# A change to a kernel

A Trainium2 kernel in Tile. Each change is traced through the code before it is run; then its result is given, and at the end why.

## The inputs

From the reference program:

~~~python
D_MODEL = 2048
BATCH = 1
SEQ = 256
DEPTH = 2
W_CONV = D_MODEL // 2
HEAD_DIM = 64
N_Q_HEADS = (D_MODEL // 2) // HEAD_DIM
N_KV_HEADS = N_Q_HEADS // 4
GQA_GROUP = N_Q_HEADS // N_KV_HEADS
W_ATT = N_Q_HEADS * HEAD_DIM
W_KV = N_KV_HEADS * HEAD_DIM
W_MIX = W_CONV + W_ATT
IN_SPLITS = [W_CONV, W_CONV, W_CONV, W_ATT, W_KV, W_KV, W_ATT]
W_IN = sum(IN_SPLITS)
CONV_WIDTH = 31
CONV_PAD = CONV_WIDTH // 2
WINDOW = 128
BLK = 128
NUM_BUCKETS = 32
MAX_DISTANCE = 128
PLE_DIM = 256
EPS = 1e-6
NEG = -1e30
kernel_name = "hybrid_conv_swa_parallel_encoder"
_drawn_inputs = setup_inputs
def setup_inputs(seed: int = 0) -> dict:
    key = jax.random.key(seed)
    ks = jax.random.split(key, 16)
    f32 = jnp.float32
    nrm = lambda k, shp, s: (jax.random.normal(k, shp, f32) * s)
    return {
        "x": nrm(ks[0], (BATCH, SEQ, D_MODEL), 1.0),
        "p": nrm(ks[1], (DEPTH, BATCH, SEQ, PLE_DIM), 1.0),
        "norm_g": 1.0 + nrm(ks[2], (DEPTH, D_MODEL), 0.02),
        "w_in": nrm(ks[3], (DEPTH, D_MODEL, W_IN), D_MODEL ** -0.5),
        "conv_w": nrm(ks[4], (DEPTH, CONV_WIDTH, W_CONV), CONV_WIDTH ** -0.5),
        "conv_b": nrm(ks[5], (DEPTH, W_CONV), 0.02),
        "cln_g": 1.0 + nrm(ks[6], (DEPTH, W_CONV), 0.02),
        "cln_b": nrm(ks[7], (DEPTH, W_CONV), 0.02),
        "sink": nrm(ks[8], (DEPTH, N_Q_HEADS), 0.5),
        "rel_bias": nrm(ks[9], (NUM_BUCKETS, N_Q_HEADS), 0.5),
        "w_out": nrm(ks[10], (DEPTH, W_MIX, D_MODEL), W_MIX ** -0.5),
        "w_pe": nrm(ks[11], (DEPTH, PLE_DIM, D_MODEL), PLE_DIM ** -0.5),
        "pe_g": 1.0 + nrm(ks[12], (DEPTH, D_MODEL), 0.02),
        "w_pg": nrm(ks[13], (DEPTH, D_MODEL, D_MODEL), D_MODEL ** -0.5),
        "final_g": 1.0 + nrm(ks[14], (D_MODEL,), 0.02),
    }
def setup_inputs(seed=0):
    import zlib
    import numpy as np
    out = dict(_drawn_inputs(seed))
    spreads = {}
    factors = {'norm_g': 6.237,
     'conv_b': 4.911,
     'cln_g': 8.0,
     'cln_b': 8.0,
     'sink': 8.0,
     'pe_g': 23.48,
     'final_g': 7.728}
    for name, (base, spread) in spreads.items():
        noise = np.random.default_rng([zlib.crc32(name.encode()), seed]).standard_normal(out[name].shape)
        drawn = base * np.exp(spread * noise) if base else spread * noise
        out[name] = __import__('jax').numpy.asarray(drawn.astype(out[name].dtype))
    for name, factor in factors.items():
        out[name] = (out[name] * factor).astype(out[name].dtype)
    return out
~~~

## The kernel

This version passes the check below. Lines that stand in the diff are not repeated here, as marked.

~~~python
from contextlib import ExitStack
import numpy as np
import concourse.bass as bass
import concourse.tile as tile
from concourse import mybir
from concourse.masks import make_identity
from concourse._compat import with_exitstack
F32 = mybir.dt.float32
F32R = mybir.dt.float32r
AF = mybir.ActivationFunctionType
ALU = mybir.AluOpType
PSUM = bass.MemoryType.PSUM
DRAM = bass.MemoryType.DRAM
P = 128
D = 2048
S = 256
DEPTH = 2
KT = D // P
W_CONV = 1024
NCT = W_CONV // P
HD = 64
NQ = 16
NKV = 4
W_ATT = NQ * HD
W_KV = NKV * HD
TAPS = 31
PAD = TAPS // 2
PLE = 256
EPS = 1e-6
NEG = -1e30
NUM_BUCKETS = 32
MAX_DISTANCE = 128
WINDOW = 128
NREL = 2 * S - 1
HALF = 1024
OFF_VAL, OFF_GLU, OFF_Z = 0, W_CONV, 2 * W_CONV
OFF_Q = 3 * W_CONV
OFF_K = OFF_Q + W_ATT
OFF_V = OFF_K + W_KV
# ... lines 40 to 45 stand in the diff
def backwards(a):
    (ps, pn), (st, n) = a.ap
    return bass.AP(a.tensor, a.offset + st * (n - 1), [[ps, pn], [-st, n]])
def tile_cols(j):
    return np.arange(j * P, (j + 1) * P)
def weight_halves():
    out = []
# ... lines 53 to 73 stand in the diff
        out.append(("w_out", tile_cols(j), 0, 8))
    for j in range(NB_FIRST, KT):
        out.append(("w_out", tile_cols(j), 8, 8))
        out.append(("w_out", tile_cols(j), 0, 8))
    for j in range(KT):
        std("w_pg", tile_cols(j))
    return out
HALVES = weight_halves()
NHALF = len(HALVES)
NCHUNK = NHALF // 2
PW = 16 + TAPS * NCT + 3 * NCT + 16
PO_G, PO_CW, PO_CB, PO_LG, PO_LB, PO_PE = 0, 16, 16 + TAPS * NCT, 16 + (TAPS + 1) * NCT, 16 + (TAPS + 2) * NCT, 16 + (TAPS + 3) * NCT
# ... lines 86 to 94 stand in the diff
    dram = ctx.enter_context(tc.tile_pool(name="dram", bufs=1, space=DRAM))
    def bigt(name, dt=F32):
# ... lines 97 to 104 stand in the diff
        r = wraw.tile([P, 2, HALF], F32, tag="raw", name=f"raw{c}")
        nc.sync.dma_start(r.rearrange("p a b -> p (a b)"), wst[c])
        raws[c] = r
    def split(h):
        raw = raws[h // 2][:, h % 2, :]
        hi = wspl.tile([P, HALF], F32R, tag="hi", name=f"hi{h}")
        lo = wspl.tile([P, HALF], F32R, tag="lo", name=f"lo{h}")
# ... lines 112 to 148 stand in the diff
    make_identity(nc, ident)
    ones = cst.tile([P, P], F32, name="ones")
    nc.vector.memset(ones, 1.0)
    mhalf = cst.tile([P, 2], F32, name="mhalf")
    nc.vector.memset(mhalf, -0.5)
# ... lines 154 to 174 stand in the diff
        t = wk.tile([P, 2, 3 * P], F32, name=f"bias{i}", tag="bias", bufs=2)
        base = fscr[2 * i:2 * i + 2, :]
# ... lines 177 to 211 stand in the diff
        return a.unsqueeze(1).broadcast_to([P, 2, S])
    def mm3(o, wh, wl, xh, xl, start, stop):
        nc.tensor.matmul(o, wh, xh, start=start, stop=False, skip_group_check=True)
        nc.tensor.matmul(o, wh, xl, start=False, stop=False, skip_group_check=True)
        nc.tensor.matmul(o, wl, xh, start=False, stop=stop, skip_group_check=True)
# ... lines 217 to 232 stand in the diff
            step(b[:, x, :], X, x == 0, False)
            step(b[:, x, :], X, False, True)
        return b
# ... lines 236 to 274 stand in the diff
                if s == 0:
                    continue
                lo_, hi_ = max(0, -s), min(S, S - s)
# ... lines 278 to 300 stand in the diff
            Cursor.h += 1
            hi, lo = (x.rearrange("p (k c) -> p k c", k=4) for x in get(n))
            for kk in range(4):
                k = 4 * q + kk
                for b in range(2):
                    xh, xl = (hg[x][k // 8][:, k % 8, b * P:(b + 1) * P] for x in range(2))
                    o = vb[b][:, 0, :]
                    nc.tensor.matmul(o, xh, hi[:, kk, :], start=(k == 0), stop=False)
                    nc.tensor.matmul(o, xl, hi[:, kk, :], start=False, stop=False)
                    nc.tensor.matmul(o, xh, lo[:, kk, :], start=False, stop=(k == KT - 1))
# ... lines 311 to 368 stand in the diff
                for hh in range(2):
# ... lines 370 to 392 stand in the diff
            for t in range(NCT):
                nc.tensor.matmul(mb[:, 0, :], ones, acc[:, t, :], start=(t == 0), stop=(t == NCT - 1))
            mu = wk.tile([P, S], F32, name="mu", tag="mu", bufs=1)
# ... lines 396 to 479 stand in the diff
                resid(j - 1, ob[j // 2])
        for j in range(NB_FIRST, KT, 2):
            b = bank(f"o{l}_{j}")
            for x in range(2):
# ... lines 484 to 521 stand in the diff
    ret = (rel > 0).astype(np.int32) * half
    n = np.abs(rel)
    max_exact = half // 2
    large = max_exact + (np.log(np.maximum(n, 1) / max_exact) / np.log(MAX_DISTANCE / max_exact)
                         * (half - max_exact)).astype(np.int32)
    large = np.minimum(large, half - 1)
    return ret + np.where(n < max_exact, n, large), n <= WINDOW
def band_onehot():
    b, band = buckets()
    m = np.zeros((NUM_BUCKETS + 1, NREL), np.float32)
    m[np.where(band, b, NUM_BUCKETS), np.arange(NREL)] = -1.0
    return np.ascontiguousarray(m[:, ::-1])
def rows(v):
    return np.asarray(v).reshape(-1, P).T
def pack(inputs):
    x, p = (np.asarray(inputs[k]) for k in ("x", "p"))
    W = {k: np.asarray(inputs[k]) for k in ("w_in", "w_out", "w_pg", "w_pe")}
    perm = np.concatenate([np.arange(W_CONV)] + [W_CONV + head_cols(i) for i in range(8)])
    W["w_out"] = W["w_out"][:, perm, :]
    wst = np.empty((DEPTH * NCHUNK, P, 2, HALF), np.float32)
    for l in range(DEPTH):
        for n, (name, cols, k0, nk) in enumerate(HALVES):
            w = W[name][l]
            if name == "w_pe":
                w = w[:, cols * 512:(cols + 1) * 512].reshape(2, P, 4, P).transpose(1, 2, 0, 3)
            else:
                w = w[k0 * P:(k0 + nk) * P][:, cols].reshape(nk, P, len(cols)).transpose(1, 0, 2)
            c = l * NHALF + n
            wst[c // 2, :, c % 2, :] = w.reshape(P, HALF)
    heads = np.array(PAIRS).reshape(-1)
    par = []
    for l in range(DEPTH):
        cw = np.asarray(inputs["conv_w"])[l].reshape(TAPS, NCT, P).transpose(2, 1, 0).reshape(P, -1)
        par += [rows(inputs["norm_g"][l]), cw, rows(inputs["conv_b"][l]), rows(inputs["cln_g"][l]),
                rows(inputs["cln_b"][l]), rows(inputs["pe_g"][l])]
    par.append(rows(inputs["final_g"]))
    return {
        "xT": np.ascontiguousarray(x[0].T.reshape(KT, P, S).transpose(1, 0, 2)),
        "pT": np.ascontiguousarray(p[:, 0].transpose(0, 2, 1).reshape(DEPTH, 2, P, S).transpose(0, 2, 1, 3)),
        "wst": wst.reshape(DEPTH * NCHUNK, P, 2 * HALF),
        "par": np.ascontiguousarray(np.concatenate(par, axis=1)),
        "relb": np.ascontiguousarray(np.asarray(inputs["rel_bias"])[:, heads]),
        "sinkp": np.ascontiguousarray(np.asarray(inputs["sink"])[:, heads].reshape(-1)),
        "onehot": band_onehot(),
    }
def kernel(**inputs):
    import concourse.bacc as _bacc
    from concourse.bass_utils import run_bass_kernel_spmd as _run
    nc = _bacc.Bacc("TRN2", target_bir_lowering=False, num_devices=1)
    arrays, args = {}, []
    for name, a in pack(inputs).items():
        arrays[f"in_{name}"] = a
        args.append(nc.dram_tensor(f"in_{name}", a.shape, mybir.dt.from_np(a.dtype), kind="ExternalInput").ap())
    args.append(nc.dram_tensor("out_t", (P, KT, S), F32, kind="ExternalOutput").ap())
    with tile.TileContext(nc) as tc:
        trunk_kernel(tc, *args)
    r = _run(nc, [arrays], core_ids=[0])
    o = np.asarray(r.results[0]["out_t"])
    return np.ascontiguousarray(o.transpose(2, 1, 0).reshape(1, S, D))
~~~

## The check

Each version is built for the chip and then run in the instruction-level simulator with its race detector on. The run must end, and the outputs must be finite and agree with the reference within bounds. A version can fail by a data race, a semaphore race, a deadlock, NaN or inf, wrong values, a read of memory that it has not written, or a refusal by the build. The simulator fills memory that was never written with NaN and refuses most reads of bytes that still belong to an earlier tile. Tile gives a tile its slot at its first write; tiles of one tag take their slots in the order in which the code first writes them, while other ready work may be reordered; a deadlock over slots is found when the kernel is built.

## Change 1, to the kernel above

~~~diff
--- before.py
+++ after.py
@@ -40,6 +40,11 @@
 OFF_BZ = OFF_V + W_KV
 PAIRS = [(8 * t + i, 8 * t + 4 + i) for t in range(2) for i in range(4)]
 NB_FIRST = 14
+NSPL = 5
+MAN = 'DVE,PE,Activation'
+NWARM = 4
+QQ = ((5, 6), (2, 3))
+FIRST_TILES = [(0, 1)] + [(t,) for t in range(2, NCT)]
 def head_cols(i):
     a, b = PAIRS[i]
     return np.concatenate([np.arange(a * HD, (a + 1) * HD), np.arange(b * HD, (b + 1) * HD)])
@@ -53,21 +58,23 @@
     def std(name, cols):
         out.append((name, cols, 0, 8))
         out.append((name, cols, 8, 8))
-    for t in range(NCT):
-        std("w_in", OFF_VAL + tile_cols(t))
-        std("w_in", OFF_GLU + tile_cols(t))
+    for q in range(4):
+        out.append(("w_pe", q, 0, 2))
+    for ts in FIRST_TILES:
+        for k0 in (0, 8):
+            for t in ts:
+                for off in (OFF_VAL, OFF_GLU):
+                    out.append(("w_in", off + tile_cols(t), k0, 8))
     for t in range(2):
         std("w_in", OFF_K + tile_cols(t))
     for q in range(4):
         out.append(("w_in", OFF_V + np.arange(W_KV), 4 * q, 4))
-    for i in range(8):
-        std("w_in", OFF_BZ + head_cols(i))
-    for i in range(8):
-        std("w_in", OFF_Q + head_cols(i))
+    for i in range(0, 8, 2):
+        for off in (OFF_BZ, OFF_Q):
+            for x in range(2):
+                std("w_in", off + head_cols(i + x))
     for t in range(NCT):
         std("w_in", OFF_Z + tile_cols(t))
-    for q in range(4):
-        out.append(("w_pe", q, 0, 2))
     for j in range(NB_FIRST):
         out.append(("w_out", tile_cols(j), 8, 8))
     for j in range(NB_FIRST):
@@ -86,9 +93,12 @@
 @with_exitstack
 def trunk_kernel(ctx: ExitStack, tc: tile.TileContext, xT, pT, wst, par, relb, sinkp, onehot, out):
     nc = tc.nc
-    big = ctx.enter_context(tc.tile_pool(name="big", bufs=12))
+    ET = mybir.EngineType
+    if MAN:
+        ctx.enter_context(tc.manual_schedule(engines={getattr(ET, x) for x in MAN.split(",")}))
+    big = ctx.enter_context(tc.tile_pool(name="big", bufs=10))
     wraw = ctx.enter_context(tc.tile_pool(name="wraw", bufs=3))
-    wspl = ctx.enter_context(tc.tile_pool(name="wspl", bufs=4))
+    wspl = ctx.enter_context(tc.tile_pool(name="wspl", bufs=NSPL))
     cst = ctx.enter_context(tc.tile_pool(name="cst", bufs=1))
     wk = ctx.enter_context(tc.tile_pool(name="wk", bufs=2))
     ps = ctx.enter_context(tc.tile_pool(name="ps", bufs=8, space=PSUM))
@@ -97,8 +107,8 @@
         return big.tile([P, 8, S], dt, tag="big", name=name)
     def bank(name):
         return ps.tile([P, 2, S], F32, tag="ps", name=name)
-    LD, LS = 3, 3
-    state = {"raw": -1, "spl": -1}
+    LD, LS = 3, NSPL - 1
+    state = {"raw": -1, "spl": 3, "credit": 0.0}
     raws, spl = {}, {}
     TOT = NHALF * DEPTH
     def load(c):
@@ -112,37 +122,82 @@
         nc.scalar.copy(hi, raw)
         nc.vector.tensor_sub(lo, raw, hi.bitcast(F32))
         spl[h] = (hi, lo)
-    def get(h):
-        while state["spl"] < min(h + LS, TOT - 1):
+    def ahead(h):
+        while state["spl"] < min(h, TOT - 1):
             n = state["spl"] + 1
             while state["raw"] < min(n // 2 + LD - 1, TOT // 2 - 1):
                 state["raw"] += 1
                 load(state["raw"])
-            split(n)
+            if HALVES[n % NHALF][0] != "w_pe":
+                split(n)
             state["spl"] = n
+    def get(h):
+        r = h % NHALF
+        if r < 12:
+            ahead(h + (r | 1) + 2 - r)
+        else:
+            ahead(h - r + NHALF + 5 if r + LS >= NHALF else h + LS)
         return spl.pop(h)
     conv_q, side = [], []
-    def pump(taps=4):
-        while taps > 0 and conv_q:
+    RATES = (3.3, 2.6, 3.3)
+    def pump(taps=None):
+        taps = RATES[(Cursor.h % NHALF > 4 + 32 + 8 + 12) + (Cursor.h % NHALF > 4 + 32 + 8 + 32 + 4)] if taps is None else taps
+        state["credit"] += taps
+        while state["credit"] >= 1 and conv_q:
+            g = conv_q.pop(0)
             try:
-                next(conv_q[0])
-                taps -= 1
+                next(g)
+                state["credit"] -= 1
+                conv_q.insert(1, g)
             except StopIteration:
-                conv_q.pop(0)
+                pass
+        if not conv_q:
+            state["credit"] = 0.0
         for g in list(side):
             try:
                 next(g)
             except StopIteration:
                 side.remove(g)
+    def later(f, *args):
+        def g():
+            f(*args)
+            return
+            yield
+        side.append(g())
+    def wait(n):
+        for _ in range(n):
+            yield
     def drain():
         while conv_q or side:
             pump(64)
+    zeros = wk.tile([P, S], F32, name="zeros", tag="sq", bufs=3)
+    nc.vector.memset(zeros, 0.0)
+    wb = bank("warm")
+    for _ in range(NWARM):
+        nc.tensor.matmul(wb[:, 0, :], zeros[:, 0:P], zeros, start=True, stop=True)
+    def load_p(l):
+        pf = wk.tile([P, 2, S], F32, name=f"p{l}", tag="v", bufs=1)
+        (nc.sync if l == 0 else nc.gpsimd).dma_start(pf, pT[l])
+        return pf
+    def load_half(c, x):
+        if x == 0:
+            raws[c] = wraw.tile([P, 2, HALF], F32, tag="raw", name=f"raw{c}")
+        nc.sync.dma_start(raws[c][:, x, :], wst[c, :, x * HALF:(x + 1) * HALF])
+    def load_x(k):
+        nc.sync.dma_start(h[k // 8][:, k % 8:k % 8 + 4, :], xT[:, k:k + 4, :])
     h = [bigt(f"x{i}") for i in range(2)]
-    for i in range(2):
-        for q in range(2):
-            nc.scalar.dma_start(h[i][:, 4 * q:4 * q + 4, :], xT[:, 8 * i + 4 * q:8 * i + 4 * q + 4, :])
+    pf = load_p(0)
+    load_half(0, 0)
+    load_x(0)
+    load_half(0, 1)
+    load_x(4)
+    load_half(1, 0)
+    load_x(8)
+    load_x(12)
+    load_half(1, 1)
+    state["raw"] = 1
     pars = cst.tile([P, DEPTH * PW + 16], F32, name="pars")
-    nc.scalar.dma_start(pars, par)
+    nc.sync.dma_start(pars, par)
     def pcol(l, o):
         return pars[:, l * PW + o:l * PW + o + 1]
     ident = cst.tile([P, P], F32, name="ident")
@@ -154,21 +209,22 @@
     relt = cst.tile([NUM_BUCKETS + 1, NQ], F32, name="relt")
     nc.vector.memset(relt[NUM_BUCKETS:NUM_BUCKETS + 1, :], NEG)
     nc.gpsimd.dma_start(relt[0:NUM_BUCKETS, :], relb)
-    oh = wk.tile([NUM_BUCKETS + 1, NREL], F32, name="oh", tag="sq")
+    oh = wk.tile([NUM_BUCKETS + 1, NREL], F32, name="oh", tag="sq", bufs=3)
     nc.gpsimd.dma_start(oh, onehot)
     sinkt = cst.tile([P, DEPTH * NQ], F32, name="sinkt")
     nc.gpsimd.dma_start(sinkt, sinkp.partition_broadcast(P))
     nsink = cst.tile([P, DEPTH * NQ], F32, name="nsink")
-    nc.vector.tensor_scalar(nsink, sinkt, -1.0, None, ALU.mult)
     kpad = [[cst.tile([P, 2, S], F32R, name=f"kpad{t}{x}") for x in "hl"] for t in range(2)]
     for t in range(2):
         for k in kpad[t]:
             nc.gpsimd.memset(k.bitcast(F32), 0.0)
     fscr = dram.tile([NQ, 512], F32, name="fscr")
+    hscr = dram.tile([P, KT, S], F32, name="hscr")
     def bias_prep():
+        nc.vector.tensor_scalar(nsink, sinkt, -1.0, None, ALU.mult)
         b = bank("fps").rearrange("p a b -> p (a b)")
         nc.tensor.matmul(b[0:NQ, 0:NREL], relt, oh, start=True, stop=True)
-        fs = wk.tile([NQ, NREL], F32, name="fs", tag="sq")
+        fs = wk.tile([NQ, NREL], F32, name="fs", tag="sq", bufs=3)
         nc.vector.tensor_copy(fs, b[0:NQ, 0:NREL])
         nc.gpsimd.dma_start(fscr[:, 0:NREL], fs)
     def load_bias(i):
@@ -177,35 +233,39 @@
         src = bass.AP(base.tensor, base.offset, [[1, P], [512, 2], [1, 3 * P]])
         nc.gpsimd.dma_start(t, src)
         return t
-    def rstd(acc_halves, dim, name, bcast=True):
-        res = {}
-        def run():
-            c = bank(name + "c")
-            n = len(acc_halves)
-            for b in range(2):
-                for x, a in enumerate(acc_halves):
-                    nc.tensor.matmul(c[:, 0, b:b + 1], a[:, b * P:(b + 1) * P], ones[:, 0:1],
-                                     start=(x == 0 and b == 0), stop=(x == n - 1), skip_group_check=True)
-            v = wk.tile([P, 2], F32, name=name + "v", tag="rv")
-            nc.vector.tensor_scalar(v, c[:, 0, 0:2], 1.0 / dim, EPS, ALU.mult, ALU.add)
-            col = wk.tile([P, 2], F32, name=name + "col", tag="rcol")
-            nc.gpsimd.tensor_tensor(col, v, mhalf, ALU.pow)
-            res["col"] = col
-            dg = wk.tile([P, 2, P], F32, name=name + "dg", tag="rdg", bufs=1)
-            for b in range(2):
-                nc.vector.tensor_scalar(dg[:, b, :], ident, col[:, b:b + 1], None, ALU.mult)
-            yield
-            bb = bank(name + "b")
-            nc.tensor.matmul(bb[:, 0, :], ones, dg.rearrange("p a b -> p (a b)"), start=True, stop=True)
-            rb = wk.tile([P, S], F32, name=name + "rb", tag="rb")
-            nc.scalar.copy(rb, bb[:, 0, :])
-            res["b"] = rb
-        return run(), res
+    def rstd_col(parts, dim, name):
+        c = bank(name + "c")
+        for b in range(2):
+            for x, a in enumerate(parts):
+                nc.tensor.matmul(c[:, 0, b:b + 1], a[:, b * P:(b + 1) * P], ones[:, 0:1],
+                                 start=(x == 0 and b == 0), stop=(x == len(parts) - 1), skip_group_check=True)
+        v = wk.tile([P, 2], F32, name=name + "v", tag="rv")
+        nc.vector.tensor_scalar(v, c[:, 0, 0:2], 1.0 / dim, EPS, ALU.mult, ALU.add)
+        col = wk.tile([P, 2], F32, name=name + "col", tag="rcol")
+        nc.gpsimd.tensor_tensor(col, v, mhalf, ALU.pow)
+        dg = wk.tile([P, 2, P], F32, name=name + "dg", tag="rdg", bufs=1)
+        for b in range(2):
+            nc.vector.tensor_scalar(dg[:, b, :], ident, col[:, b:b + 1], None, ALU.mult)
+        return dg
+    def rstd_row(dg, name, tag="rb", copy=True):
+        bb = bank(name + "b")
+        nc.tensor.matmul(bb[:, 0, :], ones, dg.rearrange("p a b -> p (a b)"), start=True, stop=True)
+        if not copy:
+            return bb[:, 0, :]
+        rb = wk.tile([P, S], F32, name=name + "rb", tag=tag, bufs=1)
+        nc.scalar.copy(rb, bb[:, 0, :])
+        return rb
+    def fold(a):
+        t = wk.tile([P, S], F32, name="fold", tag="sg")
+        nc.vector.tensor_add(t, a[:, 0, :], a[:, 1, :])
+        return t
+    def halves_of(a):
+        return [a[:, 0, :], a[:, 1, :]]
     def square_acc(acc, src, first, eng=None):
         if first:
             nc.scalar.activation(acc, src, AF.Square)
             return
-        sq = wk.tile([P, 2, S], F32, name="sq", tag="sq")
+        sq = wk.tile([P, 2, S], F32, name="sq", tag="sq", bufs=3)
         nc.scalar.activation(sq, src, AF.Square)
         (eng or nc.gpsimd).tensor_add(acc, acc, sq)
     def bcast2(a):
@@ -217,16 +277,20 @@
     class Cursor:
         h = 0
     def step(o, X, start, stop):
-        n = Cursor.h
-        Cursor.h += 1
-        name, _, k0, nk = HALVES[n % NHALF]
-        hi, lo = get(n)
-        hi, lo = (a.rearrange("p (k c) -> p k c", k=nk) for a in (hi, lo))
+        steps([o], X, [start], stop)
+    def steps(os, X, starts, stop):
+        parts = []
+        for _ in os:
+            name, _, k0, nk = HALVES[Cursor.h % NHALF]
+            parts.append([a.rearrange("p (k c) -> p k c", k=nk) for a in get(Cursor.h)])
+            Cursor.h += 1
         for kk in range(nk):
             k = k0 + kk
-            mm3(o, hi[:, kk, :], lo[:, kk, :], X[0][k // 8][:, k % 8, :], X[1][k // 8][:, k % 8, :],
-                start and kk == 0, stop and kk == nk - 1)
-        pump()
+            for o, (hi, lo), start in zip(os, parts, starts):
+                mm3(o, hi[:, kk, :], lo[:, kk, :], X[0][k // 8][:, k % 8, :], X[1][k // 8][:, k % 8, :],
+                    start and kk == 0, stop and kk == nk - 1)
+        for _ in os:
+            pump()
     def pair(X, name):
         b = bank(name)
         for x in range(2):
@@ -236,39 +300,83 @@
     def hilo(hi, lo, src):
         nc.scalar.copy(hi, src)
         nc.vector.tensor_sub(lo, src, hi.bitcast(F32))
-    hg = ([bigt(f"hgh{i}", F32R) for i in range(2)], [bigt(f"hgl{i}", F32R) for i in range(2)])
     hacc = wk.tile([P, 2, S], F32, name="hacc", tag="hacc")
-    def scaled(l, k0, HG):
-        for k in (k0, k0 + 1):
-            g = pcol(l, PO_G + k) if l < DEPTH else pars[:, DEPTH * PW + k:DEPTH * PW + k + 1]
-            s, a, b = h[k // 8][:, k % 8, :], HG[0][k // 8][:, k % 8, :], HG[1][k // 8][:, k % 8, :]
-            nc.scalar.activation(a, s, AF.Copy, scale=g)
-            nc.vector.scalar_tensor_tensor(b, s, g, a.bitcast(F32), ALU.mult, ALU.subtract)
-    get_first = True
-    for k in range(0, KT, 2):
-        scaled(0, k, hg)
-    def x_stats():
-        for k in range(0, KT, 2):
-            square_acc(hacc, h[k // 8][:, k % 8:k % 8 + 2, :], k == 0)
-            if k % 4 == 2:
+    for l in range(DEPTH):
+        e = [bigt(f"e{l}_{i}") for i in range(2)]
+        eacc = wk.tile([P, 2, S], F32, name="eacc", tag="hacc")
+        hg = ([], [])
+        rbs, subs = [], []
+        def operand(k, l=l, h=h, hg=hg):
+            i, kk = k // 8, k % 8
+            if kk == 0:
+                hg[0].append(bigt(f"hgh{l}_{i}", F32R))
+                hg[1].append(bigt(f"hgl{l}_{i}", F32R))
+            rb = rbs[0]
+            s = wk.tile([P, 2, S], F32, name="hn", tag="u", bufs=3)
+            for x in range(2):
+                nc.vector.scalar_tensor_tensor(s[:, x, :], h[i][:, kk + x, :], pcol(l, PO_G + k + x), rb,
+                                               ALU.mult, ALU.mult)
+            hi, lo = (x[i][:, kk:kk + 2, :] for x in hg)
+            nc.scalar.copy(hi, s)
+            return lambda: nc.vector.tensor_sub(lo, s, hi.bitcast(F32))
+        def operands(k, n):
+            for k in range(k, k + 2 * n, 2):
+                subs.append(operand(k))
+                if len(subs) > 1:
+                    subs.pop(0)()
+        for q in range(4):
+            n = Cursor.h
+            Cursor.h += 1
+            raw = raws[n // 2][:, n % 2, :].rearrange("p (j k c) -> p j k c", j=4, k=2)
+            for jj in range(0, 4, 2):
+                j = 4 * q + jj
+                b = bank("e")
+                for x in range(2):
+                    for k in range(2):
+                        nc.tensor.matmul(b[:, x, :], raw[:, jj + x, k, :], pf[:, k, :], start=x == 0 and k == 0,
+                                         stop=k == 1, skip_group_check=True)
+                if l == 0 and j // 2 < 4:
+                    for k in (4 * (j // 2), 4 * (j // 2) + 2):
+                        square_acc(hacc, h[k // 8][:, k % 8:k % 8 + 2, :], k == 0, nc.vector)
+                if l == 0 and j // 2 == 4:
+                    hsum = fold(hacc)
+                if j // 2 == QQ[l][0]:
+                    dg = rstd_col([hsum], D, f"rh{l}")
+                    ahead(Cursor.h - 1 - q + 5)
+                if j // 2 == QQ[l][1]:
+                    rbs.append(rstd_row(dg, f"rh{l}", copy=False))
+                if QQ[l][1] <= j // 2 <= QQ[l][1] + 1:
+                    operands(4 * (j // 2 - QQ[l][1]), 2)
+                nc.scalar.copy(e[j // 8][:, j % 8:j % 8 + 2, :], b)
+            pump()
+        ahead(Cursor.h + 3)
+        hsrc = xT if l == 0 else hscr
+        def embed(l=l, eacc=eacc, e=e):
+            if l == 0:
+                yield from wait(3)
+                bias_prep()
+            for j in range(0, KT, 2):
+                yield from wait(2)
+                square_acc(eacc, e[j // 8][:, j % 8:j % 8 + 2, :], j == 0)
+            yield from wait(3)
+            dg = rstd_col(halves_of(eacc), D, f"re{l}")
+            yield from wait(2)
+            eb = rstd_row(dg, f"re{l}", "reb")
+            yield from wait(50)
+            while not state["enorm"]:
                 yield
-    for l in range(DEPTH):
+            for j in range(KT):
+                d = e[j // 8][:, j % 8, :]
+                nc.vector.scalar_tensor_tensor(d, d, pcol(l, PO_PE + j), eb, ALU.mult, ALU.mult)
+                yield
+        state["enorm"] = False
+        engen = embed()
+        side.append(engen)
         a = bigt(f"a{l}")
         acc = bigt(f"acc{l}")
-        zb = None
-        rgen, rres = rstd([hacc[:, 0, :], hacc[:, 1, :]], D, f"rh{l}")
-        def stats(l=l, rgen=rgen):
-            if l == 0:
-                yield from x_stats()
-                bias_prep()
-                yield
-            yield
-            yield from rgen
-        sgen = stats()
-        side.append(sgen)
         def conv(t, l=l, a=a, acc=acc):
             w = lambda k: pcol(l, PO_CW + t * TAPS + k)
-            nc.vector.tensor_scalar(acc[:, t, :], a[:, t, :], w(PAD), pcol(l, PO_CB + t), ALU.mult, ALU.add)
+            nc.scalar.activation(acc[:, t, :], a[:, t, :], AF.Identity, bias=pcol(l, PO_CB + t), scale=w(PAD))
             yield
             for k in range(TAPS):
                 s = k - PAD
@@ -278,23 +386,32 @@
                 nc.vector.scalar_tensor_tensor(acc[:, t, lo_:hi_], a[:, t, lo_ + s:hi_ + s], w(k),
                                                acc[:, t, lo_:hi_], ALU.mult, ALU.add)
                 yield
-        for t in range(NCT):
-            b = pair(hg, f"ag{l}_{t}")
-            while "b" not in rres:
-                next(sgen, None)
-            u = wk.tile([P, 2, S], F32, name=f"u{l}_{t}", tag="u")
-            nc.vector.tensor_mul(u, b, bcast2(rres["b"]))
-            nc.scalar.activation(u[:, 1, :], u[:, 1, :], AF.Sigmoid)
-            nc.vector.tensor_mul(a[:, t, :], u[:, 0, :], u[:, 1, :])
+        def glu(t, b):
+            u = wk.tile([P, S], F32, name=f"u{l}_{t}", tag="sg")
+            nc.scalar.activation(u, b[:, 1, :], AF.Sigmoid)
+            nc.vector.tensor_mul(a[:, t, :], b[:, 0, :], u)
             conv_q.append(conv(t))
-        rb = rres["b"]
+        for ts in FIRST_TILES:
+            bs = [bank(f"ag{l}_{t}") for t in ts]
+            for n in range(2):
+                for t, b in zip(ts, bs):
+                    if len(ts) > 1:
+                        steps([b[:, 0, :], b[:, 1, :]], hg, [n == 0, False], n == 1)
+                        if n == 0:
+                            operands(8 + 4 * t, 2)
+                            if t == 1:
+                                subs.pop(0)()
+                    else:
+                        for x in range(2):
+                            step(b[:, x, :], hg, n == 0 and x == 0, n == 1)
+                    if n == 1:
+                        glu(t, b)
         b = pair(hg, f"k{l}")
-        kf = wk.tile([P, 2, S], F32, name=f"kf{l}", tag="u")
-        nc.vector.tensor_mul(kf, b, bcast2(rb))
-        for t in range(2):
-            for hh in range(2):
-                r = slice(hh * HD, (hh + 1) * HD)
-                hilo(kpad[t][0][r, hh, :], kpad[t][1][r, hh, :], kf[r, t, :])
+        quads = [(t, hh, slice(hh * HD, (hh + 1) * HD)) for t in range(2) for hh in range(2)]
+        for t, hh, r in quads:
+            nc.scalar.copy(kpad[t][0][r, hh, :], b[r, t, :])
+        for t, hh, r in quads:
+            nc.vector.tensor_sub(kpad[t][1][r, hh, :], b[r, t, :], kpad[t][0][r, hh, :].bitcast(F32))
         vb = [bank(f"v{l}_{b}") for b in range(2)]
         for q in range(4):
             n = Cursor.h
@@ -311,58 +428,57 @@
             pump()
         v = wk.tile([P, 2, W_KV], F32, name=f"v{l}", tag="v", bufs=1)
         for b in range(2):
-            nc.scalar.activation(v[:, b, :], vb[b][:, 0, :], AF.Copy, scale=rres["col"][:, b:b + 1])
+            nc.scalar.copy(v[:, b, :], vb[b][:, 0, :])
         zb = bigt(f"zb{l}")
-        for i in range(0, 8, 2):
-            b = pair(hg, f"zb{l}_{i}")
-            nc.vector.tensor_mul(zb[:, i:i + 2, :], b, bcast2(rb))
-            nc.scalar.activation(zb[:, i:i + 2, :], zb[:, i:i + 2, :], AF.Silu)
-        yb = (bigt(f"ybh{l}", F32R), bigt(f"ybl{l}", F32R))
-        def attention(i, qh, ql, l=l, v=v, zb=zb, yb=yb):
+        def attention(i, qh, ql, after, l=l, v=v, zb=zb):
             t = i // 4
+            yield from wait(after)
             bias = load_bias(i)
             yield
-            s = [None, None]
             nm = wk.tile([P, 2, 2], F32, name="nm", tag="nm")
             den = wk.tile([P, 2, 2], F32, name="den", tag="den")
+            es = wk.tile([P, 2, 2], F32, name="es", tag="es")
+            sk = sinkt[:, l * NQ + 2 * i:l * NQ + 2 * i + 2].unsqueeze(1).broadcast_to([P, 2, 2])
+            each = [(b, hh) for b in range(2) for hh in range(2)]
+            o = []
             for b in range(2):
-                o = bank("sc")
-                of = o.rearrange("p a b -> p (a b)")
+                o.append(bank("sc"))
+                of = o[b].rearrange("p a b -> p (a b)")
                 qs = slice(b * P, (b + 1) * P)
                 kh, kl = (x.rearrange("p a b -> p (a b)") for x in kpad[t])
                 nc.tensor.matmul(of, qh[:, qs], kh, start=True, stop=False)
                 nc.tensor.matmul(of, ql[:, qs], kh, start=False, stop=False)
                 nc.tensor.matmul(of, qh[:, qs], kl, start=False, stop=True)
-                s[b] = wk.tile([P, 2, S], F32, name="s", tag="s")
-                for hh in range(2):
-                    c = l * NQ + 2 * i + hh
-                    nc.vector.tensor_tensor_reduce(
-                        out=s[b][:, hh, :], in0=o[:, hh, :], in1=backwards(bias[:, hh, b * P:b * P + S]),
-                        scale=1.0, scalar=nsink[:, c:c + 1], op0=ALU.add, op1=ALU.min,
-                        accum_out=nm[:, b, hh:hh + 1])
-                for hh in range(2):
-                    nc.scalar.activation(s[b][:, hh, :], s[b][:, hh, :], AF.Exp, bias=nm[:, b, hh:hh + 1],
-                                         scale=-1.0, accum_out=den[:, b, hh:hh + 1])
-            yield
-            es = wk.tile([P, 2, 2], F32, name="es", tag="es")
-            sk = sinkt[:, l * NQ + 2 * i:l * NQ + 2 * i + 2].unsqueeze(1).broadcast_to([P, 2, 2])
+            yield
+            s = [wk.tile([P, 2, S], F32, name="s", tag="s", bufs=4) for b in range(2)]
+            for b, hh in each:
+                c = l * NQ + 2 * i + hh
+                nc.vector.tensor_tensor_reduce(
+                    out=s[b][:, hh, :], in0=o[b][:, hh, :], in1=backwards(bias[:, hh, b * P:b * P + S]),
+                    scale=1.0, scalar=nsink[:, c:c + 1], op0=ALU.add, op1=ALU.min,
+                    accum_out=nm[:, b, hh:hh + 1])
             nc.vector.tensor_add(es, nm, sk)
+            yield
+            for b, hh in each:
+                nc.scalar.activation(s[b][:, hh, :], s[b][:, hh, :], AF.Exp, bias=nm[:, b, hh:hh + 1],
+                                     scale=-1.0, accum_out=den[:, b, hh:hh + 1])
             nc.scalar.activation(es, es, AF.Exp)
+            yield
             nc.vector.tensor_add(den, den, es)
             nc.vector.reciprocal(den, den)
-            for b in range(2):
-                for hh in range(2):
-                    nc.scalar.activation(s[b][:, hh, :], s[b][:, hh, :], AF.Copy, scale=den[:, b, hh:hh + 1])
-            yield
-            pt = []
+            yield
+            for b, hh in each:
+                nc.scalar.activation(s[b][:, hh, :], s[b][:, hh, :], AF.Copy, scale=den[:, b, hh:hh + 1])
+            yield
+            o = [bank("pt") for hh in range(2)]
             for hh in range(2):
-                o = bank("pt")
                 for b in range(2):
                     for kt in range(2):
-                        nc.tensor.transpose(o[:, kt, b * P:(b + 1) * P], s[b][:, hh, kt * P:(kt + 1) * P], ident)
-                x = wk.tile([P, 2, S], F32, name="ptt", tag="ptt")
-                nc.scalar.copy(x, o)
-                pt.append(x)
+                        nc.tensor.transpose(o[hh][:, kt, b * P:(b + 1) * P], s[b][:, hh, kt * P:(kt + 1) * P], ident)
+            yield
+            pt = [wk.tile([P, 2, S], F32, name="ptt", tag="ptt") for hh in range(2)]
+            for hh in range(2):
+                nc.scalar.copy(pt[hh], o[hh])
             yield
             o = bank("av")
             for kt in range(2):
@@ -370,23 +486,22 @@
                     g = 2 * t + hh
                     nc.tensor.matmul(o[hh * HD:(hh + 1) * HD, 0, :], v[:, kt, g * HD:(g + 1) * HD], pt[hh][:, kt, :],
                                      start=(kt == 0), stop=(kt == 1))
-            yf = wk.tile([P, S], F32, name="yf", tag="yf", bufs=1)
-            nc.vector.tensor_mul(yf, o[:, 0, :], zb[:, i, :])
-            hilo(yb[0][:, i, :], yb[1][:, i, :], yf)
+            yield
+            nc.vector.tensor_mul(zb[:, i, :], o[:, 0, :], zb[:, i, :])
         for i in range(0, 8, 2):
+            b = pair(hg, f"zb{l}_{i}")
+            nc.scalar.activation(zb[:, i:i + 2, :], b, AF.Silu)
             b = pair(hg, f"q{l}_{i}")
-            qf = wk.tile([P, 2, S], F32, name="qf", tag="u")
-            nc.vector.scalar_tensor_tensor(qf, b, -(HD ** -0.5), bcast2(rb), ALU.mult, ALU.mult)
             qh = wk.tile([P, 2, S], F32R, name="qh", tag="qh")
             ql = wk.tile([P, 2, S], F32R, name="ql", tag="ql")
-            hilo(qh, ql, qf)
+            nc.scalar.mul(qh, b, -(HD ** -0.5))
+            nc.vector.scalar_tensor_tensor(ql, b, -(HD ** -0.5), qh.bitcast(F32), ALU.mult, ALU.subtract)
             for x in range(2):
-                side.append(attention(i + x, qh[:, x, :], ql[:, x, :]))
+                side.append(attention(i + x, qh[:, x, :], ql[:, x, :], 4 * x))
         za = bigt(f"za{l}")
         for t in range(0, NCT, 2):
             b = pair(hg, f"za{l}_{t}")
-            nc.vector.tensor_mul(za[:, t:t + 2, :], b, bcast2(rb))
-            nc.scalar.activation(za[:, t:t + 2, :], za[:, t:t + 2, :], AF.Silu)
+            nc.scalar.activation(za[:, t:t + 2, :], b, AF.Silu)
         ya = (bigt(f"yah{l}", F32R), bigt(f"yal{l}", F32R))
         def lnorm(l=l, acc=acc, za=za, ya=ya):
             mb = bank("mean")
@@ -396,84 +511,74 @@
             nc.scalar.mul(mu, mb[:, 0, :], 1.0 / W_CONV)
             yield
             vacc = wk.tile([P, 2, S], F32, name="vacc", tag="hacc")
-            for t in range(0, NCT, 2):
-                nc.vector.tensor_sub(acc[:, t:t + 2, :], acc[:, t:t + 2, :], bcast2(mu))
-                square_acc(vacc, acc[:, t:t + 2, :], t == 0)
-            yield
-            g, r = rstd([vacc[:, 0, :], vacc[:, 1, :]], W_CONV, "rv")
-            yield from g
-            yield
-            for t in range(0, NCT, 2):
-                q = acc[:, t:t + 2, :]
-                nc.vector.tensor_mul(q, q, bcast2(r["b"]))
-                for x in range(2):
-                    nc.scalar.activation(acc[:, t + x, :], acc[:, t + x, :], AF.Silu, bias=pcol(l, PO_LB + t + x),
-                                         scale=pcol(l, PO_LG + t + x))
-                nc.vector.tensor_mul(q, q, za[:, t:t + 2, :])
-                hilo(ya[0][:, t:t + 2, :], ya[1][:, t:t + 2, :], q)
-                if t % 4 == 2:
+            q = [acc[:, t:t + 2, :] for t in range(0, NCT, 2)]
+            for t in range(4):
+                nc.vector.tensor_sub(q[t], q[t], bcast2(mu))
+                square_acc(vacc, q[t], t == 0, nc.vector)
+                if t % 2:
                     yield
+            yield
+            dg = rstd_col(halves_of(vacc), W_CONV, f"rv{l}")
+            yield
+            yield
+            rb = rstd_row(dg, f"rv{l}")
+            yield
+            for n in range(7):
+                if n < 4:
+                    nc.vector.tensor_mul(q[n], q[n], bcast2(rb))
+                    for x in range(2):
+                        t = 2 * n + x
+                        nc.scalar.activation(acc[:, t, :], acc[:, t, :], AF.Silu, bias=pcol(l, PO_LB + t),
+                                             scale=pcol(l, PO_LG + t))
+                if 0 <= n - 1 < 4:
+                    t = n - 1
+                    nc.vector.tensor_mul(q[t], q[t], za[:, 2 * t:2 * t + 2, :])
+                    nc.scalar.copy(ya[0][:, 2 * t:2 * t + 2, :], q[t])
+                if 0 <= n - 2 < 4:
+                    t = n - 2
+                    nc.vector.tensor_sub(ya[1][:, 2 * t:2 * t + 2, :], q[t], ya[0][:, 2 * t:2 * t + 2, :].bitcast(F32))
+                yield
         while conv_q:
             try:
                 next(conv_q[0])
             except StopIteration:
                 conv_q.pop(0)
+        while any(g.__name__ == "attention" for g in side):
+            pump(0)
+        yb = (bigt(f"ybh{l}", F32R), bigt(f"ybl{l}", F32R))
+        for i in range(0, 8, 2):
+            hilo(yb[0][:, i:i + 2, :], yb[1][:, i:i + 2, :], zb[:, i:i + 2, :])
         lgen = lnorm()
+        next(lgen)
         side.append(lgen)
-        e = [bigt(f"e{l}_{i}") for i in range(2)]
-        pf = wk.tile([P, 2, S], F32, name="pf", tag="u")
-        nc.gpsimd.dma_start(pf, pT[l])
-        ph = wk.tile([P, 2, S], F32R, name="ph", tag="qh")
-        pl = wk.tile([P, 2, S], F32R, name="pl", tag="ql")
-        hilo(ph, pl, pf)
-        eacc = wk.tile([P, 2, S], F32, name="eacc", tag="hacc")
-        for q in range(4):
-            n = Cursor.h
-            Cursor.h += 1
-            hi, lo = (x.rearrange("p (j k c) -> p j k c", j=4, k=2) for x in get(n))
-            for jj in range(0, 4, 2):
-                b = bank("e")
-                for x in range(2):
-                    for k in range(2):
-                        mm3(b[:, x, :], hi[:, jj + x, k, :], lo[:, jj + x, k, :], ph[:, k, :], pl[:, k, :],
-                            x == 0 and k == 0, k == 1)
-                j = 4 * q + jj
-                d = e[j // 8][:, j % 8:j % 8 + 2, :]
-                nc.scalar.copy(d, b)
-                square_acc(eacc, d, j == 0)
-            pump()
-        egen, eres = rstd([eacc[:, 0, :], eacc[:, 1, :]], D, f"re{l}")
-        def enorm(l=l, e=e, egen=egen, eres=eres):
-            yield
-            yield from egen
-            yield
-            for j in range(KT):
-                d = e[j // 8][:, j % 8, :]
-                nc.vector.scalar_tensor_tensor(d, d, pcol(l, PO_PE + j), eres["b"], ALU.mult, ALU.mult)
-                if j % 2:
-                    yield
-        side.append(enorm())
         Y = ([ya[0], yb[0]], [ya[1], yb[1]])
-        h1 = ([None, None], [None, None])
         ob = [bank(f"o{l}_{j}") for j in range(NB_FIRST // 2)]
         for j in range(NB_FIRST):
-            if j == 0:
-                while any(True for g in side if g.__name__ == "attention"):
-                    pump(0)
             step(ob[j // 2][:, j % 2, :], Y, j % 2 == 0, False)
-        if l == 1:
-            pass
-        hN = h
-        def resid(j, b):
-            i = j // 8
-            if h1[0][i] is None:
-                h1[0][i] = bigt(f"h1h{l}_{i}", F32R)
-                h1[1][i] = bigt(f"h1l{l}_{i}", F32R)
-            d = hN[i][:, j % 8:j % 8 + 2, :]
-            nc.vector.tensor_add(d, b, d)
-            hilo(h1[0][i][:, j % 8:j % 8 + 2, :], h1[1][i][:, j % 8:j % 8 + 2, :], d)
         while lgen in side:
             pump(0)
+        h1 = ([], [])
+        def load_h(j):
+            t = wk.tile([P, 2, S], F32, name="hx", tag="u", bufs=3)
+            nc.gpsimd.dma_start(t, hsrc[:, j:j + 2, :])
+            return t
+        hx = [load_h(j) for j in (0, 2)]
+        def resid(j, b, h1=h1, l=l):
+            if j + 4 < KT:
+                hx.append(load_h(j + 4))
+            i = j // 8
+            if i == len(h1[0]):
+                h1[0].append(bigt(f"h1h{l}_{i}", F32R))
+                h1[1].append(bigt(f"h1l{l}_{i}", F32R))
+            d = hx.pop(0)
+            nc.vector.tensor_add(d, b, d)
+            hi, lo = (x[i][:, j % 8:j % 8 + 2, :] for x in h1)
+            nc.scalar.copy(hi, d)
+            sub = lambda: nc.vector.tensor_sub(lo, d, hi.bitcast(F32))
+            if j < KT - 2:
+                later(sub)
+            else:
+                sub()
         for j in range(NB_FIRST):
             step(ob[j // 2][:, j % 2, :], Y, False, True)
             if j % 2:
@@ -484,38 +589,51 @@
                 step(b[:, x, :], Y, x == 0, False)
                 step(b[:, x, :], Y, False, True)
             resid(j, b)
-        drain()
         hacc = wk.tile([P, 2, S], F32, name="hacc", tag="hacc")
         last = l == DEPTH - 1
-        nhg = ([bigt(f"nhgh{l}_{i}", F32 if last else F32R) for i in range(2)],
-               None if last else [bigt(f"nhgl{l}_{i}", F32R) for i in range(2)])
+        og = []
+        if not last:
+            pf = load_p(l + 1)
+        def gate(j, b):
+            i, jj = j // 8, j % 8
+            hh, hl = (x[i][:, jj:jj + 2, :].bitcast(F32) for x in h1)
+            hs = wk.tile([P, 2, S], F32, name="hs", tag="u", bufs=3)
+            nc.vector.tensor_add(hs, hh, hl)
+            sg = wk.tile([P, 2, S], F32, name="sg", tag="sq", bufs=3)
+            nc.scalar.activation(sg, b, AF.Sigmoid)
+            d = e[i][:, jj:jj + 2, :]
+            nc.vector.tensor_mul(d, d, sg)
+            nc.vector.tensor_add(d, d, hs)
+            if j < KT - 2:
+                square_acc(hacc, d, j == 0)
+            else:
+                sq = wk.tile([P, 2, S], F32, name="sq", tag="sq", bufs=3)
+                nc.scalar.activation(sq, d, AF.Square)
+                sq = fold(sq)
+                nc.vector.tensor_add(hsum, hsum, sq)
+            if last:
+                if jj == 0:
+                    og.append(bigt(f"og{i}"))
+                for x in range(2):
+                    nc.scalar.activation(og[i][:, jj + x, :], e[i][:, jj + x, :], AF.Copy,
+                                         scale=pars[:, DEPTH * PW + j + x:DEPTH * PW + j + x + 1])
+            elif jj == 6:
+                nc.gpsimd.dma_start(hscr[:, 8 * i:8 * i + 8, :], e[i])
+        state["enorm"] = True
+        next(engen)
+        next(engen)
         for j in range(0, KT, 2):
             b = pair(h1, f"g{l}_{j}")
-            sg = wk.tile([P, 2, S], F32, name="sg", tag="u")
-            nc.scalar.activation(sg, b, AF.Sigmoid)
-            i, jj = j // 8, j % 8
-            nc.vector.tensor_mul(sg, sg, e[i][:, jj:jj + 2, :])
-            d = h[i][:, jj:jj + 2, :]
-            nc.vector.tensor_add(d, d, sg)
-            square_acc(hacc, d, j == 0)
-            if last:
-                for x in range(2):
-                    nc.scalar.activation(nhg[0][i][:, jj + x, :], h[i][:, jj + x, :], AF.Copy,
-                                         scale=pars[:, DEPTH * PW + j + x:DEPTH * PW + j + x + 1])
-            else:
-                scaled(l + 1, j, nhg)
+            if j == KT - 2:
+                hsum = fold(hacc)
+            gate(j, b)
         drain()
-        hg = nhg
-    fgen, fres = rstd([hacc[:, 0, :], hacc[:, 1, :]], D, "rf")
-    for _ in fgen:
-        pass
-    for q in range(4):
-        for x in range(0, 4, 2):
-            j = 4 * q + x
-            d = hg[0][j // 8][:, j % 8:j % 8 + 2, :]
-            nc.vector.tensor_mul(d, d, bcast2(fres["b"]))
-        j = 4 * q
-        nc.sync.dma_start(out[:, j:j + 4, :], hg[0][j // 8][:, j % 8:j % 8 + 4, :])
+        h = e
+    rb = rstd_row(rstd_col([hsum], D, "rf"), "rf", copy=False)
+    for j in range(0, KT, 2):
+        d = og[j // 8][:, j % 8:j % 8 + 2, :]
+        nc.vector.tensor_mul(d, d, bcast2(rb))
+        nc.sync.dma_start(out[:, j:j + 2, :], d)
 def buckets():
     rel = np.arange(-(S - 1), S)
     half = NUM_BUCKETS // 2
~~~

### Trace

1. The diff in order, without judgement.
- Constants and `HALVES`: `w_pe` moves to the front; tiles 0 and 1 of `w_in` are interleaved by `k0`; BZ and Q alternate.
- Pools: `manual_schedule` for DVE, PE and Activation; `big` 12 to 10; `wspl` 4 to 5.
- `ahead`/`get`: new prefetch distances; `w_pe` halves are not split.
- `pump`, `later`, `wait`: a credit scheme for the convolutions and delayed side work.
- Start: a warm-up bank, `load_p`, `load_half`, `load_x`, all on sync. `hscr` is a new DRAM tile; tag "sq" gets 3 slots.
- `rstd_col`/`rstd_row`, `fold`, `steps`.
- `operand`/`operands` with the list `subs`: normalised hi/lo tiles `hgh`, `hgl` under tag "big".
- Embedding matmuls on raw F32; `embed`, `glu`, the `kpad` writes, attention in stages, `lnorm`, `resid` with `load_h`, `gate`, and the tail.

2. Half count: 4 (w_pe) + 32 + 4 + 4 + 32 + 16 + 32 + 32 = 156. This is even, so `raws[n // 2]` and `n % 2` stay aligned in layer 1, whose w_pe halves are 156 to 159. `pack` uses the same list, so order and data agree.

3. Raw chunks, 3 slots. Chunks 0 and 1 are loaded by hand and `state["raw"] = 1`. At `j // 2 == 5` (q=2), `ahead(Cursor.h - 1 - q + 5)` asks for half 5: n=4 gives `n // 2 + 2` = 4, so chunks 2, 3, 4 are issued. Chunk 4 takes chunk 1's slot and waits for PE reads at q=2 and 3, while splits 4 and 5 need only chunk 2. Splits 6 and 7 read chunk 3, in chunk 0's slot, whose readers ended with q=1. No cycle here.

4. Split slots, 5. At `get(6)` the target is 9; half 9 replaces half 4, whose matmuls are already in program order. At `get(12)` the target is 16, replacing half 11, also read by then. At r=152 the target is 161: half 160 replaces 151 and half 161 replaces 152. ACT waits for the matmuls of 152, which need only earlier splits. That order can proceed.

5. Big slots, 10. x0, x1, e0, e1, four `hg`, `a`, `acc` make ten. `zb` and `za` take x0 and x1 once the operands are made. `ya` and `yb` take the `hg` slots after the last `za` pair. The first two `h1` tiles take `a` and `zb`; the other two take `acc` and `za` after `lnorm`. It fits.

6. Who writes `hgl{l}_0` before its first read? `operand(k)` issues the scaling and `nc.scalar.copy(hi, s)`, but returns the low part as a closure: `return lambda: nc.vector.tensor_sub(lo, s, hi.bitcast(F32))`. Only a call of that closure writes `lo`. `operands` runs `subs.append(operand(k))` and then `if len(subs) > 1: subs.pop(0)()`, so it always leaves one closure pending.

7. Run for l=0, `QQ[0] = (5, 6)`.
- `j // 2 == 6`: `operands(0, 2)`. k=0 appended; k=2 appended, sub 0 runs. Pending: 2.
- `j // 2 == 7`: `operands(4, 2)`. k=4 appended, sub 2 runs; k=6 appended, sub 4 runs. Pending: 6.

The q loop ends there. `hgl0_0` has columns 0 to 5 written; columns 6 and 7 are not.

8. Does anything flush it before the first `steps`? After the loop come `ahead(Cursor.h + 3)` (weight splits), the definition of `embed` and `side.append(engen)`, `bigt` for `a` and `acc`, then the definitions of `conv` and `glu`. The lines left out there sit inside `conv`, next to `if s == 0: continue`. During the q loop `pump()` had empty `conv_q` and `side`. None of these touches `subs`.

9. First trip of `for ts in FIRST_TILES`: ts=(0, 1), n=0, t=0, `steps([b[:, 0, :], b[:, 1, :]], hg, [True, False], False)`. Both halves have k0=0, nk=8, so kk runs 0 to 7. At kk=6, `mm3` gets `X[1][0][:, 6, :]` as `xl`, and `nc.tensor.matmul(o, wh, xl, ...)` reads it; kk=7 reads `[:, 7, :]`. Only after this call comes `operands(8 + 4 * t, 2)`, whose k=8 append finally pops the sub of k=6. The write follows the read in the traced program.

10. Could reordering cure it? PE and DVE are both manually scheduled, and dependencies are taken from the traced accesses: the matmul has no earlier writer to wait for, and the later `tensor_sub` becomes a write-after-read behind it. So PE reads the unwritten columns every time. In layer 0 `hgl0_0` is about the sixth tile of "big" with ten slots, so its slot is fresh and holds the NaN fill.

11. Is the last closure the same trouble? At t=1 `operands(12, 2)` is followed by `subs.pop(0)()`, which writes k=14 before the n=1 trips read k 8 to 15. That end is closed; only k=6 is late. Layer 1 with `QQ[1] = (2, 3)` again leaves k=6 pending, with the same read.

12. Operand rules elsewhere. `scalar_tensor_tensor` with `rb` in PSUM has `h` in SBUF; `glu`, `kpad`, `ql` and the last `tensor_mul` each take one PSUM tensor. The Trainium skill's PSUM page allows a VectorE instruction one PSUM tensor input, which these keep. GpSimd touches no PSUM in `rstd_col`: `v` and `mhalf` are SBUF.

13. `hscr` is written by gpsimd DMAs from `e[i]` at `jj == 6` and read by `load_h` in layer 1. The two accesses share one DRAM tile, so a tracked dependency orders them. `load_p(1)` reuses tag "v" after layer 0's attention. Neither comes before step 9.

14. Ranking: the read in step 9 is certain on every schedule and occurs in the first `w_in` matmuls. The expected failure is a read of never-written SBUF, columns 6 and 7 of `hgl0_0`. Its NaN would also spread to every value accumulated in those banks, but the unwritten read itself comes first.

Verdict before the run: it reads memory that it has not written, or goes out of bounds (chance of passing: 4 in 100).

### Result

The version read memory that it had not written, or went out of bounds.

~~~text
RuntimeError: Attempt to read data for sbuf tensor hgl0_0_223 (id: 47) accessed memory that's uninitialized
~~~

## Trying a fix

Steps 6 to 9 found this fault: `hgl0_0` in the message is the low tile `bigt(f"hgl{l}_{i}", F32R)` with l=0, i=0. A repair must run the pending closure of k=6 before the first `steps`, in both layers; one call after the q loop does so.

~~~diff
--- before.py
+++ after.py
@@ -350,4 +350,6 @@
                 nc.scalar.copy(e[j // 8][:, j % 8:j % 8 + 2, :], b)
             pump()
+        while subs:
+            subs.pop(0)()
         ahead(Cursor.h + 3)
         hsrc = xT if l == 0 else hscr
~~~

The flush writes columns 6 and 7 of the first low tile before any `w_in` matmul is traced. Afterwards k=8 only waits, k=10, 12 and 14 release their predecessors, and the call at t=1 still finds one closure to pop. No tile is added; the `tensor_sub` only moves ahead of the splits, whose chunks do not depend on later work. The remaining risk is a hidden fault in slot rotation over the layer boundary, which the counts of steps 3 to 5 make unlikely. Chance of passing: 88 in 100.

The patched version passed the check.

The patched version passed the whole check, both layers included; it was not run on a chip. The patch cures the fault: the write of k=6 is now traced before the first `steps`. It gives up only the place of that subtraction, which now stands ahead of the splits of `ahead(Cursor.h + 3)` in VectorE's manual order. By the code, the call could also stand just after that line, still before the first `steps`; that place was not run.

## Why change 1 failed

The rule behind the fault is inferred from how dependencies are tracked over the traced accesses: a write traced after the read becomes a write-after-read dependency and supplies nothing to that read. The older kernel was protected because `scaled` wrote both parts immediately.

By the code, the result on a chip would be wrong too (not run): the matmul would add weights times leftover SBUF bytes into tile 0's value and gate sums, with nothing to stop it.

The trace in hindsight. Steps 6 to 9 decided it, and they hold. The message confirms the tile; columns and reader remain derived from the code. Recounted: 156 halves; chunks 2, 3 and 4 issued at the `ahead` call that asks for half 5; targets 9, 16 and 161; `hgl0_0` sixth among the "big" tiles. Step 11 holds: the k=14 closure is flushed at `t == 1`, and the late k=6 recurs in layer 1. Step 8 placed its left-out lines inside `conv`, and step 10 leaned on how the builder orders traced accesses. The slot and chunk doubts of steps 3 to 5 are settled by the patched version's pass, and a deadlock over slots already by the failing run, whose build had passed.

To carry over. When a change defers writes through a one-behind list of closures, count what is still pending at the end of each loop and check that each pending write is traced before the first instruction that reads any of the bytes it writes.
